# A change to a kernel

A Trainium2 kernel in raw Bass. Each change is traced through the code before it is run; then its result is given, and at the end why.

## The inputs

From the reference program:

~~~python
D_MODEL = 1024
BATCH = 1
SEQ = 512
DEPTH = 1
DEC_BATCH = 1
DEC_SEQ = 1024
PAST_LEN = 128
HEAD_DIM = 64
N_HEADS = D_MODEL // HEAD_DIM
A_HEADS = N_HEADS // 2
A_KV_HEADS = 2
A_GROUP = A_HEADS // A_KV_HEADS
A_RADIUS = 128
B_HEADS = N_HEADS - A_HEADS
B_DILATIONS = ((128, 1), (512, 4), (2048, 16))
A_WIDTH = A_HEADS * HEAD_DIM
A_KV_WIDTH = A_KV_HEADS * HEAD_DIM
B_WIDTH = B_HEADS * HEAD_DIM
MIX_WIDTH = A_WIDTH + B_WIDTH
IN_WIDTH = A_WIDTH + 2 * A_KV_WIDTH + 3 * B_WIDTH
N_EXPERTS = 16
N_GROUPS = 4
EXPERTS_PER_GROUP = N_EXPERTS // N_GROUPS
TOP_K = 2
D_EXPERT = 256
D_SHARED = 256
DEEPNORM_ALPHA = (2 * DEPTH) ** 0.25
DEEPNORM_BETA = (8 * DEPTH) ** -0.25
LN_EPS = 1e-5
RMS_EPS = 1e-6
kernel_name = "hybrid_bidir_window_dilated_moe_encoder"
_drawn_inputs = setup_inputs
def setup_inputs(seed: int = 0) -> dict:
    key = jax.random.key(seed)
    ks = jax.random.split(key, 22)
    nrm = jax.random.normal
    f32 = jnp.float32
    col_scale = jnp.concatenate([
        jnp.ones((A_WIDTH + A_KV_WIDTH,), f32),
        jnp.full((A_KV_WIDTH,), DEEPNORM_BETA, f32),
        jnp.ones((2 * B_WIDTH,), f32),
        jnp.full((B_WIDTH,), DEEPNORM_BETA, f32)])
    return {
        "x_prompt": nrm(ks[0], (BATCH, SEQ, D_MODEL), f32),
        "x_sample": nrm(ks[1], (DEC_BATCH, DEC_SEQ, D_MODEL), f32),
        "w_in": nrm(ks[2], (DEPTH, D_MODEL, IN_WIDTH), f32) * D_MODEL ** -0.5 * col_scale,
        "sink_a": nrm(ks[3], (DEPTH, A_HEADS), f32),
        "norm_a": 1.0 + 0.02 * nrm(ks[4], (DEPTH, A_WIDTH), f32),
        "norm_b": 1.0 + 0.02 * nrm(ks[5], (DEPTH, B_WIDTH), f32),
        "w_out": nrm(ks[6], (DEPTH, MIX_WIDTH, D_MODEL), f32) * MIX_WIDTH ** -0.5 * DEEPNORM_BETA,
        "ln1_g": 1.0 + 0.02 * nrm(ks[7], (DEPTH, D_MODEL), f32),
        "ln1_b": 0.02 * nrm(ks[8], (DEPTH, D_MODEL), f32),
        "w_router": nrm(ks[9], (D_MODEL, N_EXPERTS), f32) * D_MODEL ** -0.5,
        "router_bias": 0.01 * nrm(ks[10], (N_EXPERTS,), f32),
        "w_gate": nrm(ks[11], (DEPTH, N_EXPERTS, D_MODEL, D_EXPERT), f32) * D_MODEL ** -0.5,
        "w_up": nrm(ks[12], (DEPTH, N_EXPERTS, D_MODEL, D_EXPERT), f32) * D_MODEL ** -0.5,
        "w_down": nrm(ks[13], (DEPTH, N_EXPERTS, D_EXPERT, D_MODEL), f32) * D_EXPERT ** -0.5 * DEEPNORM_BETA,
        "ws_gate": nrm(ks[14], (DEPTH, D_MODEL, D_SHARED), f32) * D_MODEL ** -0.5,
        "ws_up": nrm(ks[15], (DEPTH, D_MODEL, D_SHARED), f32) * D_MODEL ** -0.5,
        "ws_down": nrm(ks[16], (DEPTH, D_SHARED, D_MODEL), f32) * D_SHARED ** -0.5 * DEEPNORM_BETA,
        "ln2_g": 1.0 + 0.02 * nrm(ks[17], (DEPTH, D_MODEL), f32),
        "ln2_b": 0.02 * nrm(ks[18], (DEPTH, D_MODEL), f32),
    }
def setup_inputs(seed=0):
    import zlib
    import numpy as np
    out = dict(_drawn_inputs(seed))
    spreads = {}
    factors = {}
    for name, (base, spread) in spreads.items():
        noise = np.random.default_rng([zlib.crc32(name.encode()), seed]).standard_normal(out[name].shape)
        drawn = base * np.exp(spread * noise) if base else spread * noise
        out[name] = __import__('jax').numpy.asarray(drawn.astype(out[name].dtype))
    for name, factor in factors.items():
        out[name] = (out[name] * factor).astype(out[name].dtype)
    return out
~~~

## The kernel

This version passes the check below. Parts that the changes do not touch are left out, as marked.

~~~python
import numpy as np
import concourse.bass as bass
from concourse import mybir
from contextlib import ExitStack
FP32 = mybir.dt.float32
FP32R = mybir.dt.float32r
I32 = mybir.dt.int32
U32 = mybir.dt.uint32
ALU = mybir.AluOpType
ACT = mybir.ActivationFunctionType
AX = mybir.AxisListType
P = 128
D = 1024
KD = D // P
SEQS = ((0, 512), (512, 1024))
TOKENS = 1536
TILES = TOKENS // P
HD = 64
PAIRS = 4
OW = HD + 2
# ... lines 21 to 28 left out
ST = 256
EARLY = 3
LATE = TOKENS // ST - EARLY
RT = 224
# ... lines 33 to 40 left out
UNITS = 72
BLOCK = 8
GT = 512
# ... lines 44 to 59 stand in the diff
    slopes = np.exp2(-8.0 * h / 16).astype(np.float32)
    p = np.arange(P)[:, None]
    hd8 = np.float32(8.0)
    def table(step, ok, slope, mult=None):
        t = -slope * np.abs(step).astype(np.float32)
        if mult is not None:
            t = t + np.log(np.maximum(mult, 1)).astype(np.float32)
# ... lines 67 to 77 left out
    row = np.zeros((P, 512), np.float32)
    row[:, 0:128] = np.eye(P)
    row[:, 128:256] = np.arange(P)[:, None] < np.arange(P)[None, :]
    row[:, 256:384] = np.arange(P)[None, :]
    row[:, 384:384 + COLS] = np.arange(COLS)[None, :]
    row[:, 446:446 + TILES] = np.arange(TILES)[None, :] * P + np.arange(P)[:, None] - TOKENS
    row[:, 458:462] = 3 - np.arange(4)[None, :]
    row[:, 462] = np.arange(P)
    return {"tab_a": tab_a, "tab_1": tab_1, "tab_2": tab_2, "const": row}
def encoder_layer(nc, x, w_in, sink, norm_a, norm_b, w_out, ln1_g, ln1_b, w_router, router_bias,
# ... lines 88 to 90 left out
    vb1_d = nc.dram_tensor("vb1_scratch", (TOKENS, 512), FP32, kind="Internal").ap()
    o_d = nc.dram_tensor("o_scratch", (TOKENS, 3 * PAIRS * 2 * OW), FP32, kind="Internal").ap()
    x1_d = nc.dram_tensor("x1_scratch", (TOKENS, D), FP32, kind="Internal").ap()
    acc_d = nc.dram_tensor("acc_scratch", (TOKENS + 2 * P, D), FP32, kind="Internal").ap()
    wo_d = nc.dram_tensor("wo_scratch", (P, 2 * KD * D), FP32, kind="Internal").ap()
    ctx = ExitStack()
    with ctx:
        def isb(name, *shape):
            return ctx.enter_context(nc.sbuf_tensor(name, list(shape), I32))
        def cut(tensor):
            at = [0]
# ... lines 102 to 124 left out
        gains = take(KD)
# ... lines 126 to 140 left out
        def split_pair(stack, name, words):
            return [stack.enter_context(nc.sbuf_tensor(name + part, [P, words], FP32R))
# ... lines 143 to 145 left out
        def plain(a):
            return a.bitcast(FP32)
        GU = KD * 2 * DE
        with ExitStack() as phase:
# ... lines 150 to 159 left out
            with ExitStack() as part:
                wv_hi, wv_lo = split_pair(part, "w_v", KD * 640)
                a_work = part.enter_context(nc.sbuf_tensor("a_work", [P, 3 * D + KD * 640], FP32))
# ... lines 163 to 168 left out
                wo_raw = [take(D) for _ in range(2)]
                wo_s = [take(D) for _ in range(2)]
            KA_t = phase.enter_context(nc.sbuf_tensor("KA", [P, 2 * TOKENS], FP32R))
# ... lines 172 to 175 left out
            KB_t = phase.enter_context(nc.sbuf_tensor("KB", [P, 2 * TOKENS], FP32R))
            Q1_t = phase.enter_context(nc.sbuf_tensor("Q1", [P, 4 * GT], FP32R))
            KA, KB = (t[:].rearrange("p (h n) -> p h n", h=2) for t in (KA_t, KB_t))
# ... lines 179 to 191 left out
        with ExitStack() as phase:
            w_o_t = phase.enter_context(nc.sbuf_tensor("w_o", [P, 2 * KD * D], FP32R))
            w_o = w_o_t[:].rearrange("p (k s n) -> p k s n", s=2, n=D)
            oT_hi, oT_lo = split_pair(phase, "oT", 2 * D)
            xr_t = phase.enter_context(nc.sbuf_tensor("xr", [P, 2 * D], FP32))
            xr = xr_t[:].rearrange("p (s n) -> p s n", s=2)
            phase.enter_context(nc.sbuf_tensor("raw_d_space", [P, 2 * D], FP32))
            phase.enter_context(nc.sbuf_tensor("Q4_space", [P, 2 * GT], FP32))
# ... lines 200 to 224 left out
        with ExitStack() as phase:
            phase.enter_context(nc.sbuf_tensor("xg2_space", [P, 8 * D], FP32))
# ... lines 227 to 278 left out
        ctx.enter_context(nc.sbuf_tensor("spare", [P, 512], FP32))
        raw_gu_t = ctx.enter_context(nc.sbuf_tensor("raw_gu", [P, GU], FP32))
        raw_gu = raw_gu_t[:].rearrange("p (k f) -> p k f", f=2 * DE)
        rows0 = raw_gu_t[:, 0:2 * D].rearrange("p (h d) -> p h d", d=D)
# ... lines 283 to 296 left out
        bank = [ctx.enter_context(nc.psum_tensor(f"bank{b}", [P, 512], FP32)) for b in range(8)]
# ... lines 298 to 310 left out
        S = {n: ctx.enter_context(nc.semaphore(n)) for n in names}
# ... lines 312 to 325 left out
        for g in range(3):
            s0, L = SEQS[g > 0]
            nb = L // P
            for half in range(2):
                hp = slice(HD * half, HD * half + HD)
                for t in range(4):
# ... lines 332 to 335 left out
                    rows = [(64 if m in (0, nb) else P) for m in (j, j + 1)]
# ... lines 337 to 365 left out
        HEAD = [(0, 0, 8, 0, 4), (2, 0, 3, 5, 7), (1, 0, 8, 8, 12), (2, 3, 8, 13, 18)]
        PLAN = proj_plan(HEAD + [(3, 0, 8, 19, 23), (4, 0, 8, 24, 29), (5, 0, 8, 31, 40), (6, 0, 8, 41, 51), (7, 0, 8, 52, 61),
                                 (8, 0, 8, 62, 71)])
        PLAN_LAST = proj_plan(HEAD + [(3, 0, 8, 19, 22), (4, 0, 8, 23, 28), (5, 0, 8, 30, 46)])
# ... lines 370 to 384 left out
        def hidden(a, n):
            rows = RT if EARLY <= n < LATE0 else ST
# ... lines 387 to 393 left out
        def _(sp):
# ... lines 395 to 444 left out
            def store_v(t):
                sp.wait_ge(S["v_ready"], t + 1)
                sp.dma_start(vb_t[t], vst[:, t % 2, :]).then_inc(vb_st[t % 2], 16)
                for b in range(2):
                    rows = vb1_d[P * t + 64 * b:P * t + 64 * b + 64]
                    sp.dma_start(rows.rearrange("(r s) d -> s r d", r=4), vst[64 * b:64 * b + 64, t % 2, :])\
                      .then_inc(vb_st[t % 2], 16)
            def dup(n, what, g, slot, keys):
                wait("proj_ready", n + 1)
                cols = slice(GT * g, GT * g + GT)
                for half in range(2):
                    rows = slice(HD * half, HD * half + HD)
                    for part in range(2):
                        src = plain(stage[part][rows, :])
                        if what == "k":
                            sp.dma_start(plain(keys[HD * part:HD * part + HD, half, cols]), src)\
                              .then_inc(S["dup_done"], 16)
                        else:
# ... lines 463 to 482 stand in the diff
                sp.dma_start(rbias, router_bias.partition_broadcast(P)).then_inc(S["wr_loaded"], 16)
                for c in range(2):
                    sp.dma_start(nsink[:, c:8:2], sink[4 * c:4 * c + 4].partition_broadcast(P),
                                 allow_slow_non_contiguous=True).then_inc(S["wr_loaded"], 16)
                for c in range(2):
                    sp.dma_start(gains[HD * c:HD * c + HD, 0:4],
                                 norm_a[256 * c:256 * c + 256].rearrange("(i p) -> p i", p=HD),
                                 allow_slow_non_contiguous=True).then_inc(S["gains_ld"], 16)
                sp.dma_start(gains[:, 4:8], norm_b.rearrange("(k p) -> p k", p=P),
# ... lines 492 to 494 left out
            load_w(KA0, KA0 + HD)
            for t in range(4, TILES):
                store_v(t - 4)
# ... lines 498 to 523 stand in the diff
            load_qb(0, 3)
            def store_o(b, i):
                kind, g = BLOCKS[b]
                wait("o_ready", i * 18 + 2 * b + 2)
                rows = o_d[GT * g:GT * g + GT, bass.ds(i * (2 * OW) + 2 * PAIRS * kind * OW, 2 * OW)]
                rows = rows.rearrange("(s r) e -> s r e", r=4) if kind == 2 else rows.rearrange("(t p) e -> p t e", p=P)
                sp.dma_start(rows, ost[b % 3].rearrange("p t h e -> p t (h e)")).then_inc(o_st[b % 3], 16)
            def dup_pair(n, i):
                what, g, slot = PROJ[n]
                dup(PRE + GROUPS * i + n, what, g, slot, KB)
# ... lines 534 to 537 left out
            def pair(i, last):
                if i == 0:
                    dup(PRE - 1, "k", 0, None, KB)
                else:
                    wait("qk_made", i * UNITS + 1)
                    dup(GROUPS * i + (PRE - 1), "q", 1, 1, None)
# ... lines 544 to 599 left out
                if last:
                    wait("qk_made", i * UNITS + 68)
                    sp.dma_start(ln1g, ln1_g.partition_broadcast(P)).then_inc(S["ln1_loaded"], 16)
                    sp.dma_start(ln1b, ln1_b.partition_broadcast(P)).then_inc(S["ln1_loaded"], 16)
# ... lines 604 to 616 left out
            def c_step(t, s, ok):
                if ok(2) and not (isinstance(t, int) and t < 2):
                    sp.wait_ge(S["merged"], t + 1)
                    sp.dma_start(odt[s], od_t[t + 2]).then_inc(od_ld[s], 16)
                if ok(1):
                    sp.wait_ge(S["res_done"], t)
                    sp.dma_start(xr[:, 1 - s, :], x_t[t + 1]).then_inc(xr_ld[1 - s], 16)
# ... lines 624 to 635 left out
            for q in range(EARLY):
# ... lines 637 to 646 left out
                sp.dma_start(slab[:] if q else rows0, x1_two[q]).then_inc(S["rows_ld"], 16)
# ... lines 648 to 701 left out
        def _(pe):
            def transposes(src, banks, sem, rows=P):
# ... lines 704 to 707 left out
            def three(o, w_hi, w_lo, x_hi, x_lo, first, last):
                nc.tensor.matmul(o, w_hi, x_hi, start=first, stop=False)
                nc.tensor.matmul(o, w_hi, x_lo, start=False, stop=False)
                return nc.tensor.matmul(o, w_lo, x_hi, start=False, stop=last)
# ... lines 712 to 731 left out
            for k in range(KD):
                pe.wait_ge(S["wv_made"], k + 1)
# ... lines 734 to 750 left out
            for n in range(PRE):
# ... lines 752 to 754 left out
                if n >= 2:
                    pe.wait_ge(S["proj_ready"], n - 1)
# ... lines 757 to 775 left out
            def pT(u, i, last):
                kind, half, q_hi, q_lo, k, n, tab, v = kinds[u]
                pe.wait_ge(S["exp_done"], i * UNITS + u + 1)
                at = [sum(r for r, _ in v[:c]) for c in range(len(v))]
                for c in sorted(range(len(v)), key=lambda c: -v[c][0]):
                    r = v[c][0]
                    end = nc.tensor.transpose(bank[2 + u % 2][0:r, P * c:P * c + P],
                                              prob[:, u % 2, at[c]:at[c] + r], ident)
                end.then_inc(S["pT_made"], 1)
            def pv(u, i):
# ... lines 786 to 791 left out
                o = bank[4 + (u // 4) % 2][:, HD * (u % 4):HD * (u % 4) + HD]
                for c, (r, rows) in enumerate(v):
                    end = nc.tensor.matmul(o, probT[0:r, u % 2, P * c:P * c + P], rows,
# ... lines 795 to 797 left out
            def proj_steps(g, i, last):
                for n, k in (PLAN_LAST if last else PLAN).get(g, []):
                    if k == 0:
                        pe.wait_ge(S["proj_ready"], GROUPS * i + (PRE + (1 if n == 1 else 0 if n == 2 else n - 1)))
                        if n in (1, 6, 7):
                            pe.wait_ge(S["wq_lo"], i * 6 + (8, 10, 12)[(1, 6, 7).index(n)])
                    what, group, slot = PROJ[n]
# ... lines 805 to 837 stand in the diff
            qk(0, 0, False)
            qk(1, 0, False)
            pT(0, 0, False)
# ... lines 841 to 845 left out
            def dxt(src, half, q, n):
                if n >= LATE0:
                    pe.wait_ge(S["late_ld"], 32 * (n - LATE0 + 1))
                elif n >= EARLY:
                    pe.wait_ge(S["g_ld"], (q - (EARLY - 1)) * 32)
                elif n == 1:
                    pe.wait_ge(S["rows1_ld"], 16)
                else:
                    pe.wait_ge(S["rows_ld"], 16 * (n // 2 + 1))
                if n == EARLY and half:
                    pe.wait_ge(S["hx_made"], EARLY)
                    transposes(src[:, half, :], bank[0:2], S["xgT_made"], R1)
                    return
                if n > 0 or half:
                    pe.wait_ge(S["xg_lo"], 2 * q + half)
                else:
                    pe.wait_ge(S["oT_lo"], TILES)
                if n == EARLY and half == 0:
                    pe.wait_ge(S["table_ready"], 1)
                transposes(src[:, half, :], bank[5:7] if n == 0 else bank[2:4], S["xgT_made"],
                           half_rows(n, half))
            def op(t, s, first=False, between=None):
                pe.wait_ge(S["oT_lo"], t + 1)
                if not first:
                    pe.wait_ge(S["res_done"], t)
                order = [(k, c) for k in range(KD) for c in range(2)]
                if between is not None:
                    order.sort(key=lambda kc: kc[1])
                for k, c in order:
                    if between is not None and (k, c) == (0, 1):
                        between()
                    a, b = s * D + k * P, 512 * c
                    last = three(bank[c][:], oT_hi[:, a:a + P], oT_lo[:, a:a + P],
                                 w_o[:, k, 0, b:b + 512], w_o[:, k, 1, b:b + 512], k == 0, k == KD - 1)
                last.then_inc(S["op_made"], 1)
# ... lines 881 to 885 left out
            def rt(t, first=False):
                pe.wait_ge(S["x1T_ready"], t + 1)
                if not first:
                    pe.wait_ge(S["lg_ready"], t)
                for k in range(KD):
                    last = nc.tensor.matmul(bank[4][:, 0:NE], x1T[:, k, :], w_rt[:, k, :],
# ... lines 892 to 916 stand in the diff
                    c_step(2 * i + 4 + s, s, lambda d: True, 4)
            for t in range(TILES - 2, TILES):
                c_step(t, t % 2, lambda d, t=t: 0 <= t + d < TILES, t)
            def dgu(q, s, n, after=None):
# ... lines 921 to 925 left out
                else:
                    pe.wait_ge(S["res_done"], TILES)
                w_hi, w_lo = (whole(w, 2 * DE) for w in w_gu[gu_slot(s, n)])
                x_hi, x_lo = (whole(w, 2 * P) for w in xg_of(n))
                for f in range(4):
                    if f == 2 and n > 0:
                        pe.wait_ge(S["hx_made"], q)
                    rows = RT if EARLY <= n < LATE0 else ST
                    o = bank[f // 2][:, ST * (f % 2):ST * (f % 2) + rows]
                    for k in range(KD):
                        last = three(o, w_hi[:, k, P * f:P * f + P], w_lo[:, k, P * f:P * f + P],
                                     x_hi[:, k, 0:rows], x_lo[:, k, 0:rows], k == 0, k == KD - 1)
# ... lines 938 to 941 left out
            def ddn(q, s, half, n):
# ... lines 943 to 950 left out
                rows = half_rows(n, half)
# ... lines 952 to 1037 left out
        def _(act):
            def copy(o, i):
                return nc.scalar.activation(o, i, ACT.Copy)
# ... lines 1041 to 1063 left out
                    copy(w[0][:, 512 * c:512 * c + 512], raw_w_t[:, 512 * c:512 * c + 512])\
                      .then_inc(S["wq_hi"], 1)
            def wo_high(k):
# ... lines 1067 to 1077 stand in the diff
            for k in range(KD):
                act.wait_ge(S[f"wv_ld{k}"], 32)
                copy(wv_hi[:, 640 * k:640 * k + 640], raw_v[:, k, :]).then_inc(S["wv_hi"], 1)
            for t in range(TILES):
                if 1 <= t < TILES - 1:
                    xt(t + 1)
                vproj(t)
                if t == 4:
# ... lines 1086 to 1093 stand in the diff
            for n in range(PRE - 1):
                if n in (1, 2, 3):
                    act.wait_ge(S["dup_done"], 64 * n)
# ... lines 1097 to 1109 left out
            def exps(u, i, last):
                act.wait_ge(S["biased"], i * UNITS + u + 1)
                n, o = kinds[u][5], ost[u // BLOCK % 3][:, u % 4, kinds[u][1], :]
                nc.scalar.activation(prob[:, u % 2, 0:n], prob[:, u % 2, 0:n], ACT.Exp, scale=-1.0,
                                     bias=o[:, HD:HD + 1], accum_out=o[:, HD + 1:HD + 2])\
                  .then_inc(S["exp_done"], 1)
            def results(q, i):
                act.wait_ge(S["pv_made"], i * 18 + q + 1)
                copy(ost[q // 2 % 3][:, :, q % 2, 0:HD],
                     bank[4 + q % 2][:, 0:4 * HD].rearrange("p (t e) -> p t e", e=HD)).then_inc(S["o_ready"], 1)
# ... lines 1120 to 1127 stand in the diff
                    if g == (0 if i else 2):
                        act.wait_ge(S["dup_done"], 64 * (i * 3 + (4 if i else 3)))
                        act.wait_ge(S["dup_q"], 128 * (i * 6 + (1 if i else 2)))
                        proj_high(GROUPS * i + PRE - 1, FIRST_BANK[PRE - 1], i == 0)
                    for n in range(LAST_GROUPS if last else GROUPS - 1):
                        if end[n] == g - 1:
                            stage_free(n, i)
                            proj_high(GROUPS * i + (PRE + n), (PROJ_BANK_LAST if last else PROJ_BANK)[n], PROJ[n][0] == "k")
                    if g in splits(last):
                        m = splits(last)[g]
                        w_split(3 * i + (3 + m), (w_q, w_k, w_q)[m])
                    if (at := unit_at(g + 2, i, last)) is not None:
# ... lines 1140 to 1148 stand in the diff
                        if g == SQUARES[t]:
                            squares(t, t % 2, x1s[:, 1, 0:512])
                        if g == SCALED[t]:
# ... lines 1152 to 1165 left out
            def scaled(t, s):
                act.wait_ge(S["rms_rstd"], t + 1)
                for h in range(2):
                    last = nc.scalar.activation(om_of(t, s)[:, 512 * h:512 * h + 512], om_of(t, s)[:, 512 * h:512 * h + 512],
                                                ACT.Copy, scale=rms[:, s, h:h + 1])
# ... lines 1171 to 1174 left out
            def high(dst, at, step, banks, sem, rows=P):
                view = dst[:].rearrange("p (k c) -> p k c", c=step)[:, at // step:at // step + KD,
                                                                  at % step:at % step + rows]
                copy(view[:, 0:4, :], banks[0][:].rearrange("p (k c) -> p k c", c=P)[:, :, 0:rows])
                copy(view[:, 4:8, :], banks[1][:].rearrange("p (k c) -> p k c", c=P)[:, :, 0:rows]).then_inc(sem, 1)
            def oT_high(t, s, banks=bank[5:7]):
                act.wait_ge(S["oT_made"], t + 1)
                high(oT_hi, s * D, P, banks, S["oT_hi"])
# ... lines 1183 to 1188 left out
            def store_x1(t, s):
                act.wait_ge(S["x1_ready"], t + 1)
                act.dma_start(x1_t[t], x1s[:, s, :]).then_inc(S["x1_st1" if s else "x1_st0"], 16)
            def xg_high(q, half, n, banks=bank[2:4]):
                act.wait_ge(S["xgT_made"], 2 * q + half + 1)
# ... lines 1194 to 1200 stand in the diff
                    lg(t - 4)
                if ok(-3):
                    x1t(t - 3)
                if ok(2):
                    norm(t + 2, s)
                if n == TILES - 1:
                    xg_high(0, 0, 0, bank[5:7])
                if ok(-1) and ok(0):
                    store_x1(t - 1, 1 - s)
            def gu_high(n_k, k, w):
                nc.scalar.activation(w[0][:, bass.ds(k * 512, 512)], raw_gu.rearrange("p k f -> p (k f)")
                                     [:, bass.ds(k * 512, 512)], ACT.Copy).then_inc(S["wg_hi"], 1)
            x1_t = x1_d.rearrange("(t p) d -> t p d", p=P)
            exps(0, 0, False)
            exps(1, 0, False)
# ... lines 1216 to 1227 stand in the diff
                for s in range(2):
                    c_step(2 * i + 4 + s, s, lambda d: True)
                    gu_high(0, 2 * i + 2 + s, gu1)
            for t in range(TILES - 2, TILES):
                c_step(t, t % 2, lambda d, t=t: 0 <= t + d < TILES, t)
# ... lines 1233 to 1242 left out
            def dn_split(q, n):
                if n == 0:
                    act.wait_ge(S["wd_ld"], 16)
                    act.wait_ge(S["res_done"], TILES)
# ... lines 1247 to 1252 left out
            def y_rows(q, half):
# ... lines 1254 to 1258 left out
                rows = half_rows(EARLY, half)
# ... lines 1260 to 1352 left out
        def _(dve):
# ... lines 1354 to 1360 left out
            def xt(t):
                dve.wait_ge(S["xs_hi"], t + 1)
                for c in range(2):
                    hi, lo = (xT[:, t // 4, part, 4 * c:4 * c + 4, P * (t % 4):P * (t % 4) + P] for part in range(2))
                    last = V.tensor_tensor(lo, bank[2 * (t % 2) + c][:].rearrange("p (k c) -> p k c", c=P),
                                           plain(hi), ALU.subtract)
                last.then_inc(S["xts_ready"], 1)
            def w_split(n, w):
                for c in range(2):
                    dve.wait_ge(S["wq_hi"], n * 2 + (c + 1))
                    V.tensor_tensor(w[1][:, 512 * c:512 * c + 512], raw_w_t[:, 512 * c:512 * c + 512],
                                    plain(w[0][:, 512 * c:512 * c + 512]), ALU.subtract).then_inc(S["wq_lo"], 1)
            def proj_low(n, b, mod4):
# ... lines 1374 to 1376 left out
                V.tensor_tensor(lo, sums, plain(hi), ALU.subtract).then_inc(S["proj_ready"], 1)
            xt(0)
            xt(1)
            for k in range(KD):
                dve.wait_ge(S["wv_hi"], k + 1)
                V.tensor_tensor(wv_lo[:, 640 * k:640 * k + 640], raw_v[:, k, :],
                                plain(wv_hi[:, 640 * k:640 * k + 640]), ALU.subtract).then_inc(S["wv_made"], 1)
            def wo_low(k):
# ... lines 1385 to 1398 stand in the diff
                proj_low(n, FIRST_BANK[n], False)
                if n == 2:
                    w_split(2, w_k)
            def bias(u, i, last):
                kind, half, q_hi, q_lo, k, n, tab, v = kinds[u]
# ... lines 1404 to 1409 left out
                V.tensor_tensor_reduce(out=prob[:, u % 2, 0:n], in0=bank[u % 2][:, 0:n], in1=tab,
                                       scale=-(HD ** -0.5), scalar=BIG, op0=ALU.add, op1=ALU.min,
                                       accum_out=ost[u // BLOCK % 3][:, u % 4, half, HD:HD + 1])\
                 .then_inc(S["biased"], 1)
            def pT(u, i):
# ... lines 1415 to 1418 left out
                else:
                    for c, (r, _) in enumerate(v):
# ... lines 1421 to 1423 left out
            def pair(i, last):
                end = group_end(PLAN_LAST if last else PLAN)
                for g in range(UNITS):
                    if (at := unit_at(g + 2, i, last)) is not None:
                        bias(*at)
                    if (at := unit_at(g + 1, i, last)) is not None:
                        pT(*at[0:2])
                    if g == (0 if i else 2):
                        proj_low(GROUPS * i + PRE - 1, FIRST_BANK[PRE - 1], i == 0)
                    for n in range(LAST_GROUPS if last else GROUPS - 1):
                        if end[n] == g - 1:
                            proj_low(GROUPS * i + (PRE + n), (PROJ_BANK_LAST if last else PROJ_BANK)[n], PROJ[n][0] == "k")
# ... lines 1436 to 1448 stand in the diff
                                dve.wait_ge(S["wr_loaded"], 64)
                                V.tensor_scalar(nsink, nsink, -1.0, None, ALU.mult)
                                dve.drain()
# ... lines 1452 to 1457 left out
            def low(dst, hi, at, step, banks, sem, rows=P):
                dv, hv = (a[:].rearrange("p (k c) -> p k c", c=step)[:, at // step:at // step + KD,
                                                                   at % step:at % step + rows]
                          for a in (dst, hi))
                for c in range(2):
                    last = V.tensor_tensor(dv[:, 4 * c:4 * c + 4, :],
                                           banks[c][:].rearrange("p (k c) -> p k c", c=P)[:, :, 0:rows],
                                           plain(hv[:, 4 * c:4 * c + 4, :]), ALU.subtract)
                last.then_inc(sem, 1)
            def oT_low(t, s, banks=bank[5:7]):
                dve.wait_ge(S["oT_hi"], t + 1)
                low(oT_lo, oT_hi, s * D, P, banks, S["oT_lo"])
            def residual(t, s, n, banks=bank[0:2]):
                dve.drain()
                dve.wait_ge(S["op_made"], t + 1)
                dve.wait_ge(xr_ld[s], n)
                for c in range(2):
                    last = V.scalar_tensor_tensor(res[:, 512 * c:512 * c + 512], xr[:, s, 512 * c:512 * c + 512],
                                                  ALPHA, banks[c][:], ALU.mult, ALU.add)
                last.then_inc(S["res_done"], 1)
            def ln1_stats(t, s):
                dve.drain()
                for c in range(2):
                    V.bn_stats(bst[:, c, :], res[:, 512 * c:512 * c + 512])
                dve.drain()
                V.bn_aggr(mv[:, s, :], bst.rearrange("p a b -> p (a b)")).then_inc(S["ln_var"], 1)
            def ln1_apply(t, s, n):
                dve.wait_ge(S["ln_rstd"], t + 1)
                if n is not None:
                    dve.wait_ge(x1_st[s], n)
                    dve.wait_ge(S["x1T_made"], t - 1)
                V.scalar_tensor_tensor(res, res, mv[:, s, 0:1], ln1g, ALU.subtract, ALU.mult)
                dve.drain()
                V.scalar_tensor_tensor(x1s[:, s, :], res, rstd[:, s, :], ln1b, ALU.mult, ALU.add)\
                 .then_inc(S["x1_ready"], 1)
            def heads(s):
                return odt[s].rearrange("p (k h e) -> p k h e", k=3, e=OW)
            def merge_max(t, s, n):
# ... lines 1496 to 1502 left out
                V.tensor_tensor(mD[:, 3, :], mM[:, 0, :], nsink, ALU.subtract).then_inc(S["merge_need"], 1)
            def merge_factors(t, s):
                dve.wait_ge(S["merge_exp"], t + 1)
                V.tensor_tensor(mL, mD[:, 0:3, :], heads(s)[:, :, :, HD + 1], ALU.mult)
# ... lines 1507 to 1512 left out
                V.tensor_tensor(mW[:, 0:2, :], mD[:, 0:2, :], mR, ALU.mult)
                V.tensor_tensor(mW[:, 2, :], mD[:, 2, :], mR[:, 1, :], ALU.mult)
                dve.drain()
            def merge_rows(t, s, parts=(0, 1, 2)):
                o2 = junk2.rearrange("p (h e) -> p h e", e=HD)
                if 0 in parts:
                    V.tensor_tensor(om_of(t, s)[:, 512:1024].rearrange("p (h e) -> p h e", e=HD), heads(s)[:, 1, :, 0:HD],
                                    mW[:, 1, :].unsqueeze(2).to_broadcast([P, 8, HD]), ALU.mult)
                if 1 in parts:
                    V.tensor_tensor(o2, heads(s)[:, 2, :, 0:HD],
                                    mW[:, 2, :].unsqueeze(2).to_broadcast([P, 8, HD]), ALU.mult)
                if 2 in parts:
                    V.tensor_tensor(om_of(t, s)[:, 0:512].rearrange("p (h e) -> p h e", e=HD), heads(s)[:, 0, :, 0:HD],
                                    mW[:, 0, :].unsqueeze(2).to_broadcast([P, 8, HD]), ALU.mult)
                    dve.drain()
                    V.tensor_tensor(om_of(t, s)[:, 512:1024], om_of(t, s)[:, 512:1024], junk2, ALU.add).then_inc(S["merged"], 1)
            def xg_low(q, half, n, banks=bank[2:4]):
                dve.wait_ge(S["xg_hi"], 2 * q + half + 1)
                hi, lo = xg_of(n)
# ... lines 1532 to 1559 stand in the diff
                    c_step(2 * i + 4 + s, s, i + 2, lambda d: True)
            for t in range(TILES - 2, TILES):
                c_step(t, t % 2, t // 2, lambda d, t=t: 0 <= t + d < TILES, t)
            def gu_split(q, s, n):
                flat = raw_gu.rearrange("p k f -> p (k f)")
                w_hi, w_lo = w_gu[gu_slot(s, n)]
                for k in range(KD):
                    w = slice(512 * k, 512 * k + 512)
                    dve.wait_ge(S["wg_hi"], (q - (EARLY - 1)) * KD + (k + 1))
                    V.tensor_tensor(w_lo[:, w], flat[:, w], plain(w_hi[:, w]), ALU.subtract)\
                     .then_inc(S["wg_lo"], 1)
            def dn_split(q, n):
                flat = raw_d.rearrange("p k n -> p (k n)")
                for c in range(4):
                    w = slice(512 * c, 512 * c + 512)
                    dve.wait_ge(S["wd_hi"], c + 1 if n == 0 else (q - (EARLY - 1)) * 4 + (c + 1))
                    V.tensor_tensor(wd_lo[:, w], flat[:, w], plain(wd_hi[:, w]), ALU.subtract)\
                     .then_inc(S["wd_lo"], 1)
            def add_shared(q, tile, half):
# ... lines 1579 to 1583 left out
                for c in range(2):
                    b = base[:, 2 * tile + half, 512 * c:512 * c + 512]
                    last = V.scalar_tensor_tensor(b, bank[4 + 2 * half + c][:], 1.0 / ALPHA, b, ALU.mult, ALU.add)
# ... lines 1587 to 1591 left out
            def h_low(q, s, n):
                dve.wait_ge(S["h_hi"], q + 1)
                V.tensor_tensor(hidden(h_lo[:, s * 512:s * 512 + 512], n), hidden(hx[:, s, :], n),
                                hidden(plain(h_hi[:, s * 512:s * 512 + 512]), n), ALU.subtract).then_inc(S["h_lo"], 1)
# ... lines 1596 to 1654 left out
            def route_groups():
# ... lines 1656 to 1662 left out
                V.scalar_tensor_tensor(flat(msk[:, 0:TILES, :]).rearrange("p (n f) -> p n f", f=4),
                                       flat(grank).unsqueeze(2).to_broadcast([P, TILES * NGRP, 4]), 0.5,
                                       flat(rank).rearrange("p (n f) -> p n f", f=4),
                                       ALU.is_lt, ALU.mult).then_inc(S["cum_need"], 1)
# ... lines 1667 to 1770 left out
            def z_out(t):
                if t == Z_ORDER[0]:
                    dve.wait_ge(S["ln2_loaded"], 32)
                dve.wait_ge(S["z_rstd"], Z_ORDER.index(t) + 1)
# ... lines 1775 to 1830 left out
        def _(pool):
# ... lines 1832 to 1836 left out
            def c_step(t, s, ok, k=None):
                if ok(2):
                    pool.wait_ge(S["squares"], t + 3)
                    rsqrt(rms[:, s, :], ssq[:, s, :], eps_rms).then_inc(S["rms_rstd"], 1)
                if ok(-1):
                    pool.wait_ge(S["ln_var"], t)
                    rsqrt(rstd[:, 1 - s, :], mv[:, 1 - s, 1:2], eps_ln).then_inc(S["ln_rstd"], 1)
                if k is not None:
                    pool.wait_ge(S["wg_hi"], k + 1)
                    w = bass.ds(k * 512, 512)
                    G.tensor_tensor(gu1[1][:, w], raw_gu.rearrange("p k f -> p (k f)")[:, w],
                                    plain(gu1[0][:, w]), ALU.subtract).then_inc(S["wg_lo"], 1)
            def place_queries(i, g, last):
                slot, u = Q[(3 + g) % 2], i * UNITS + 24 + 16 * g
                for half in range(2):
# ... lines 1852 to 1855 left out
                        pool.wait_ge(S["q_placed"], 6 * i + 2 * g + 1)
                    for part in range(2):
                        to = (slot[:, 0] if half else Q4)[:, part, :]
# ... lines 1859 to 1864 stand in the diff
                        for t in (-2, -1):
                            c_step(t, t % 2, lambda d: d == 2)
                    place_queries(i, g, i == PAIRS - 1)
            for t in range(4):
                c_step(t, t % 2, lambda d, t=t: 0 <= t + d < TILES, t - 2 if t >= 2 else None)
            with pool.Fori(0, TILES // 2 - 3) as i:
                for s in range(2):
                    c_step(2 * i + 4 + s, s, lambda d: True, 2 * i + 2 + s)
            for t in range(TILES - 2, TILES + 1):
                c_step(t, t % 2, lambda d, t=t: 0 <= t + d < TILES)
# ... lines 1875 to 1877 left out
            def gather(q):
# ... lines 1879 to 1882 left out
                for h in range(2):
                    rows = half_rows(EARLY, h)
                    G.indirect_dma_start(out=xg[0:rows, h, :], out_offset=None, in_=x1_d,
                                         in_offset=bass.IndirectOffsetOnAxis(ap=idc[0:rows, h:h + 1].bitcast(U32),
# ... lines 1887 to 1890 left out
            def add_to_tokens(q):
# ... lines 1892 to 1900 left out
                for half in range(2):
                    pool.wait_ge(S["y_read0" if half == 0 else "y_read1"], q + 1)
                    pool.sem_inc(S["stores_begun"], 1)
                    rows = half_rows(EARLY, half)
# ... lines 1905 to 1927 left out
            for n, t in enumerate(Z_ORDER):
                if t in Z_BN:
                    pool.wait_ge(S["z_bn"], Z_BN.index(t) + 1)
                else:
                    pool.wait_ge(S["z_var"], Z_ACT.index(t) + 1)
# ... lines 1933 to 1959 left out
~~~

## The check

Each version is built for the chip and then run in the instruction-level simulator with its race detector on. The run must end, and the outputs must be finite and agree with the reference within bounds. A version can fail by a data race, a semaphore race, a deadlock, NaN or inf, wrong values, a read of memory that it has not written, or a refusal by the build. The simulator fills memory that was never written with NaN and refuses most reads of bytes that still belong to an earlier tile.

## Change 1, to the kernel above

~~~diff
--- before.py
+++ after.py
@@ -44,16 +44,16 @@
 PRE = 6
 GROUPS = 9
 LAST_GROUPS = 6
-WO_LOADS = (14, 16, 18, 20, 31, 33, 35, 37)
-MERGES = (46, 51, 56, 61)
-SQUARES = (51, 56, 61, 66)
-SCALED = (53, 58, 67, 70)
-OT_UNITS = (55, 67)
-OP_PLAN = {58 + n // 2: tuple((0, m) for m in (n, n + 1)) for n in range(0, 16, 2)}
-OP_PLAN.update({69 + n // 2: tuple((1, m) for m in (n, n + 1)) for n in range(0, 6, 2)})
-OP_REST = 6
-RES_UNIT = 66
-EARLY_OP = 2
+WO_LOADS = range(13, 45)
+MERGES = (46, 54, 62)
+SQUARES = (51, 59, 67)
+SCALED = (53, 61, 69)
+OT_UNIT, OT1_UNIT = 55, 71
+OP_UNIT = 58
+OP_UNITS = 14
+WARM = range(35, 55)
+WARM_BANK = 6
+WO_TILES = (3, 4, 5, 6, 7, 8, 9, 10)
 BIG = 3.0e38
 def constants():
     h = np.arange(1, 17, dtype=np.float32)
@@ -463,20 +463,6 @@
                             for other in range(2):
                                 sp.dma_start(plain(Q[slot][HD * other:HD * other + HD, half, part, :]), src)\
                                   .then_inc(S["dup_q"], 16)
-            def load_wo(k):
-                if k == 0:
-                    sp.wait_ge(S["wv_made"], KD)
-                if k > 1:
-                    sp.wait_ge(S["wo_lo"], 2 * k - 2)
-                for c in range(2):
-                    row = 256 * c + HD * k if k < 4 else P * k + HD * c
-                    sp.dma_start(wo_raw[k % 2][HD * c:HD * c + HD, :], w_out[row:row + HD])\
-                      .then_inc(S["wo_ld1" if k % 2 else "wo_ld0"], 16)
-            def store_wo(k):
-                sp.wait_ge(S["wo_lo"], 2 * k + 2)
-                for part in range(2):
-                    sp.dma_start(wo_d[:, (2 * k + part) * D:(2 * k + part + 1) * D], wo_s[part])\
-                      .then_inc(S["wo_st"], 16)
             def load_small():
                 sp.dma_start(cst[:, P:512], const[:, P:512]).then_inc(S["c_loaded"], 16)
                 sp.dma_start(w_rt, w_router.rearrange("(k p) e -> p k e", p=P)).then_inc(S["wr_loaded"], 16)
@@ -498,26 +484,17 @@
                 load_x(t)
                 if t == 4:
                     load_small()
-                if t >= 7:
-                    store_wo(t - 7)
-                if t >= 5:
-                    load_wo(t - 5)
                 if t == 8:
                     load_qa(0, 1)
             for t in range(TILES - 4, TILES):
                 store_v(t)
-                if t == TILES - 4:
-                    store_wo(5)
-                    load_wo(7)
-                if t == TILES - 3:
-                    store_wo(6)
-            store_wo(7)
             load_kb(0, 2)
             for s in range(2):
                 sp.wait_ge(vb_st[s], 48 * (TILES // 2) + 16)
             sp.dma_start(tA, tab_a[0]).then_inc(S["ta_loaded"], 16)
             sp.dma_start(t1, tab_1[0]).then_inc(S["t1_loaded"], 16)
             sp.dma_start(t2, tab_2[0]).then_inc(S["t2_loaded"], 16)
+            sp.wait_ge(S["wo_st"], 32 * KD)
             for n in range(PRE - 1):
                 what, g = FIRST[n]
                 dup(n, what, g, g, KA)
@@ -805,33 +782,38 @@
                     proj(w_q if what == "q" else w_k, group, k, (PROJ_BANK_LAST if last else PROJ_BANK)[n])
             def ot(t, s, banks=bank[5:7]):
                 pe.wait_ge(S["om_ready"], t + 1)
-                if isinstance(t, int) and t == 1:
-                    pe.wait_ge(S["res_done"], 1)
-                if not isinstance(t, int) or t > 3:
+                if not isinstance(t, int) or t > 2:
                     pe.wait_ge(S["oT_lo"], t)
                 transposes(om_of(t, s), banks, S["oT_made"])
-            def op_early(t, n):
+            def op_first(n):
                 k, c = n % KD, n // KD
                 if n == 0:
-                    pe.wait_ge(S["oT_lo"], t + 1)
-                if t == 0 and n in (0, 4):
-                    pe.wait_ge(S["wo_back1" if n else "wo_back0"], 64)
-                a = t * D + k * P
-                last = three(bank[6 + c][:], oT_hi[:, a:a + P], oT_lo[:, a:a + P],
+                    pe.wait_ge(S["oT_lo"], 1)
+                if n in (0, 4):
+                    pe.wait_ge(S["wo_back1" if n else "wo_back0"], 256)
+                last = three(bank[6 + c][:], oT_hi[:, k * P:k * P + P], oT_lo[:, k * P:k * P + P],
                              w_o[:, k, 0, 512 * c:512 * c + 512], w_o[:, k, 1, 512 * c:512 * c + 512],
                              k == 0, k == KD - 1)
                 if n == 2 * KD - 1:
                     last.then_inc(S["op_made"], 1)
+            def warm(i, count):
+                pe.wait_ge(S["proj_ready"], GROUPS * i + PRE + 5)
+                for c in range(count):
+                    nc.tensor.matmul(bank[WARM_BANK][:], KB[:, 0, 0:P], KB[:, c, 0:GT], start=True, stop=True)
             def pair(i, last):
                 for g in range(UNITS):
                     if (at := unit_at(g + 2, i, last)) is not None:
                         qk(*at)
                     proj_steps(g, i, last)
-                    if last and g in OT_UNITS:
+                    if last and g in WARM:
+                        warm(i, 1 if PLAN_LAST.get(g) else 2)
+                    if last and g == OT_UNIT:
                         pe.wait_ge(S["proj_ready"], PRE + GROUPS * i + LAST_GROUPS)
-                        ot(OT_UNITS.index(g), OT_UNITS.index(g), bank[6:8])
-                    for t, n in OP_PLAN.get(g, ()) if last else ():
-                        op_early(t, n)
+                        ot(0, 0, bank[6:8])
+                    if last and OP_UNIT <= g < OP_UNIT + OP_UNITS:
+                        op_first(g - OP_UNIT)
+                    if last and g == OT1_UNIT:
+                        ot(1, 1, bank[0:2])
                     if (at := unit_at(g + 1, i, last)) is not None:
                         pT(*at)
                     pv(g, i)
@@ -892,25 +874,21 @@
                                             start=k == 0, stop=k == KD - 1)
                 last.then_inc(S["lg_made"], 1)
             def c_step(t, s, ok, n):
-                op(t, s, n == EARLY_OP, (lambda: dxt(rows0, 1, 0, 0)) if n == TILES - 1 else None)
+                op(t, s, n == 1, (lambda: dxt(rows0, 1, 0, 0)) if n == TILES - 1 else None)
                 if ok(-2):
-                    if n == EARLY_OP:
-                        pe.wait_ge(S["oT_lo"], 4)
                     x1t(t - 2, s, n == 2)
                 if ok(2):
-                    if n == EARLY_OP:
-                        pe.wait_ge(S["res_done"], 2)
+                    if n == 1:
+                        pe.wait_ge(S["res_done"], 1)
                     ot(t + 2, s)
                 if n == TILES - 2:
                     dxt(rows0, 0, 0, 0)
                 if ok(-3):
                     rt(t - 3, n == 3)
-            for n in range(OP_REST, 2 * KD):
-                if n == 3 * KD // 2:
-                    ot(2, 0, bank[4:6])
-                op_early(1, n)
-            ot(3, 1, bank[2:4])
-            for t in range(EARLY_OP, 4):
+            for n in range(OP_UNITS, 2 * KD):
+                op_first(n)
+            ot(2, 0, bank[4:6])
+            for t in range(1, 4):
                 c_step(t, t % 2, lambda d, t=t: 0 <= t + d < TILES, t)
             with pe.Fori(0, TILES // 2 - 3) as i:
                 for s in range(2):
@@ -1067,11 +1045,9 @@
                 if k == 0:
                     act.wait_ge(S["gains_ld"], 48)
                 act.wait_ge(S["wo_ld1" if k % 2 else "wo_ld0"], 32 * (k // 2) + 32)
-                if k > 0:
-                    act.wait_ge(S["wo_st"], 32 * k)
                 for c in range(2):
                     w = slice(512 * c, 512 * c + 512)
-                    nc.scalar.activation(wo_s[0][:, w].bitcast(FP32R), wo_raw[k % 2][:, w], ACT.Copy,
+                    nc.scalar.activation(wo_s[k % 2][:, w].bitcast(FP32R), wo_raw[k % 2][:, w], ACT.Copy,
                                          scale=gains[:, k:k + 1]).then_inc(S["wo_hi"], 1)
             xt(0)
             xt(1)
@@ -1086,8 +1062,8 @@
                     w_split(0, w_k)
                 if t == 9:
                     w_split(1, w_q)
-                if t >= 4:
-                    wo_high(t - 4)
+                if t in WO_TILES:
+                    wo_high(WO_TILES.index(t))
             def proj_high(n, b, mod4):
                 act.wait_ge(S["proj_made"], n + 1)
                 copy(*by_place(stage[0][:], bank[b][:], mod4)).then_inc(S["proj_hi"], 1)
@@ -1120,8 +1096,8 @@
             def wo_back(k):
                 if k == 0:
                     act.wait_ge(S["wo_st"], 32 * KD)
-                at = slice(2 * k * D, 2 * k * D + 2 * D)
-                act.dma_start(plain(w_o_t[:, at]), wo_d[:, at]).then_inc(S["wo_back1" if k >= 4 else "wo_back0"], 16)
+                at = slice(512 * k, 512 * k + 512)
+                act.dma_start(plain(w_o_t[:, at]), wo_d[:, at]).then_inc(S["wo_back1" if k >= 16 else "wo_back0"], 16)
             def pair(i, last):
                 end = group_end(PLAN_LAST if last else PLAN)
                 for g in range(UNITS):
@@ -1140,9 +1116,10 @@
                         exps(*at)
                     if last and g in WO_LOADS:
                         wo_back(WO_LOADS.index(g))
-                    if last and g - 1 in OT_UNITS:
-                        t = OT_UNITS.index(g - 1)
-                        oT_high(t, t, bank[6:8])
+                    if last and g == OT_UNIT + 1:
+                        oT_high(0, 0, bank[6:8])
+                    if last and g == OT1_UNIT:
+                        oT_high(1, 1, bank[0:2])
                     for t, m in enumerate(MERGES if last else ()):
                         if g == m + 1:
                             merge_exp(t)
@@ -1194,7 +1171,7 @@
                 high(xg_of(n)[0], half * P, 2 * P, banks, S["xg_hi"], half_rows(n, half))
             def c_step(t, s, ok, n=4):
                 if ok(1):
-                    oT_high(t + 1, 1 - s, bank[2:4] if n == EARLY_OP else bank[5:7])
+                    oT_high(t + 1, 1 - s, bank[4:6] if n == 1 else bank[5:7])
                 if ok(2):
                     merge_exp(t + 2)
                 if ok(-4):
@@ -1216,12 +1193,11 @@
             for i in range(PAIRS):
                 pair(i, i == PAIRS - 1)
             act.wait_ge(S["o_ready"], 18 * PAIRS)
-            oT_high(2, 0, bank[4:6])
-            store_x1(0, 0)
+            c_step(1, 1, lambda d: d < 3 and d >= -1, 1)
             act.wait_ge(S["wg_ld0"], 32)
             act.wait_ge(S["wg_ld1"], 32)
             act.wait_ge(S["y_zeroed"], 32)
-            for t in range(EARLY_OP, 4):
+            for t in range(2, 4):
                 c_step(t, t % 2, lambda d, t=t: 0 <= t + d < TILES, t)
                 gu_high(0, t - 2, gu1)
             with act.Fori(0, TILES // 2 - 3) as i:
@@ -1385,14 +1361,14 @@
                 for c in range(2):
                     w = slice(512 * c, 512 * c + 512)
                     dve.wait_ge(S["wo_hi"], 2 * k + c + 1)
-                    V.scalar_tensor_tensor(wo_s[1][:, w].bitcast(FP32R), wo_raw[k % 2][:, w], gains[:, k:k + 1],
-                                           wo_s[0][:, w], ALU.mult, ALU.subtract).then_inc(S["wo_lo"], 1)
+                    V.scalar_tensor_tensor(wo_raw[k % 2][:, w].bitcast(FP32R), wo_raw[k % 2][:, w], gains[:, k:k + 1],
+                                           wo_s[k % 2][:, w], ALU.mult, ALU.subtract).then_inc(S["wo_lo"], 1)
             for t in range(2, TILES):
                 xt(t)
                 if t == 6:
                     w_split(0, w_k)
-                if t >= 5:
-                    wo_low(t - 5)
+                if t - 1 in WO_TILES:
+                    wo_low(WO_TILES.index(t - 1))
             w_split(1, w_q)
             wo_low(KD - 1)
             for n in range(PRE - 1):
@@ -1436,13 +1412,10 @@
                     if g in splits(last):
                         m = splits(last)[g]
                         w_split(3 * i + (3 + m), (w_q, w_k, w_q)[m])
-                    if last and g - 1 in OT_UNITS:
-                        t = OT_UNITS.index(g - 1)
-                        oT_low(t, t, bank[6:8])
-                    if last and g == RES_UNIT:
-                        residual(0, 0, 16, bank[6:8])
-                    if last and g == RES_UNIT + 1:
-                        ln1_stats(0, 0)
+                    if last and g == OT_UNIT + 1:
+                        oT_low(0, 0, bank[6:8])
+                    if last and g == OT1_UNIT:
+                        oT_low(1, 1, bank[0:2])
                     for t, m in enumerate(MERGES if last else ()):
                         if g == m:
                             if t == 0:
@@ -1532,28 +1505,28 @@
                 low(lo, hi, half * P, 2 * P, banks, S["xg_lo"], half_rows(n, half))
             def c_step(t, s, m, ok, n=4):
                 if ok(-1):
-                    residual(t - 1, 1 - s, (m + s) * 16, bank[6:8] if n == EARLY_OP else bank[0:2])
+                    residual(t - 1, 1 - s, (m + s) * 16, bank[6:8] if n == 1 else bank[0:2])
                 if ok(2):
                     merge_max(t + 2, s, m * 16 + 32)
                 if ok(1):
-                    oT_low(t + 1, 1 - s, bank[2:4] if n == EARLY_OP else bank[5:7])
+                    oT_low(t + 1, 1 - s, bank[4:6] if n == 1 else bank[5:7])
                 if ok(2):
                     merge_factors(t + 2, s)
                     merge_rows(t + 2, s)
                 if n == TILES - 1:
                     xg_low(0, 0, 0, bank[5:7])
+                if n == 1:
+                    dve.wait_ge(S["ln1_loaded"], 32)
                 if ok(-1):
                     ln1_stats(t - 1, 1 - s)
                     ln1_apply(t - 1, 1 - s, None if isinstance(t, int) and t < 3 else (m + s - 1) * 16)
+            dve.wait_ge(S["wo_st"], 32 * KD)
             bias(0, 0, False)
             bias(1, 0, False)
             pT(0, 0)
             for i in range(PAIRS):
                 pair(i, i == PAIRS - 1)
-            oT_low(2, 0, bank[4:6])
-            dve.wait_ge(S["ln1_loaded"], 32)
-            ln1_apply(0, 0, None)
-            for t in range(EARLY_OP, 4):
+            for t in range(1, 4):
                 c_step(t, t % 2, t // 2, lambda d, t=t: 0 <= t + d < TILES, t)
             with dve.Fori(0, TILES // 2 - 3) as i:
                 for s in range(2):
@@ -1859,6 +1832,21 @@
                         end = G.tensor_copy(to.rearrange("c (r s) -> c r s", r=4),
                                             plain(slot[:, half, part, :]).rearrange("c (s r) -> c r s", r=4))
                     end.then_inc(S["q_placed"], 1)
+            def load_wo(k):
+                for c in range(2):
+                    row = 256 * c + HD * k if k < 4 else P * k + HD * c
+                    pool.dma_start(wo_raw[k % 2][HD * c:HD * c + HD, :], w_out[row:row + HD])\
+                        .then_inc(S["wo_ld1" if k % 2 else "wo_ld0"], 16)
+            pool.wait_ge(S["wv_made"], KD)
+            load_wo(0)
+            load_wo(1)
+            for k in range(KD):
+                pool.wait_ge(S["wo_lo"], 2 * k + 2)
+                for part, rows in enumerate((wo_s[k % 2], wo_raw[k % 2])):
+                    pool.dma_start(wo_d[:, (2 * k + part) * D:(2 * k + part + 1) * D], rows).then_inc(S["wo_st"], 16)
+                if k + 2 < KD:
+                    pool.wait_ge(S["wo_st"], 32 * k + 32)
+                    load_wo(k + 2)
             for i in range(PAIRS):
                 for g in range(3):
                     if i == PAIRS - 1 and g == 2:
~~~

### Trace

**Step 1. Inventory.**
- Constants: `WO_LOADS` becomes 32 units, three `MERGES`, `OT_UNIT`, `OT1_UNIT`, `OP_UNIT`, `WARM`, `WO_TILES = (3, …, 10)`.
- SP: `load_wo` and `store_wo` leave; a wait for `wo_st` ≥ 32·KD is added before the `dup` loop.
- PE: `op_early` becomes `op_first` (banks 6, 7), `warm` writes bank 6, `ot(1)` goes to banks 0:2, `c_step` starts at t = 1.
- ACT: `wo_high` writes `wo_s[k % 2]` without its `wo_st` wait and runs on `WO_TILES`; `wo_back` moves 512 columns; `oT_high(1)` reads banks 0:2; `c_step(1)` is added.
- DVE: `wo_low` writes into `wo_raw[k % 2]` in place; its call condition changes; the early residual leaves; a `wo_st` wait precedes `bias`.
- Pool: loads and stores w_out itself, using `wo_ld0`/`wo_ld1`, `wo_lo`, `wo_st`.

**Step 2. Pool loop semaphores.** The loop waits for `wo_lo` ≥ 2k+2, issues two stores that each add 16 to `wo_st`, waits for `wo_st` ≥ 32k+32, then calls `load_wo(k + 2)`. At k = 0: `wo_lo` ≥ 2, `wo_st` reaches 32, load 2 starts. At k = 5: `wo_st` ≥ 192, load 7. At k = 6 there is no wait, so stores 6 and 7 can be in flight together; the only later waits ask for 32·KD = 256, the full total, so a mixture cannot satisfy them early. `wo_ld0` receives 32 per even load, and load 2 starts only after store 0, so the ACT wait `32 * (k // 2) + 32` is exact. The Trainium skill's DMA page says that only the full count shows that data landed, and these waits ask for it.

**Step 3. Does ACT overwrite `wo_s[k % 2]` while store k−2 reads it?** The removed line is `act.wait_ge(S["wo_st"], 32 * k)`. For k = 2, ACT waits for `wo_ld0` ≥ 64, which needs load 2, issued after `wo_st` ≥ 32, that is, after both stores of k = 0. For k = 7, load 7 follows `wo_st` ≥ 192, so store 5 has ended. For k = 0, 1 the slots are fresh. The load wait closes it.

**Step 4. First load.** `pool.wait_ge(S["wv_made"], KD)` replaces the same wait on SP. `wo_raw` is carved by `take` in lines partly left out; `raw_v` has then been read by ACT (`wv_hi`) and DVE (`wv_made`). Nothing printed contradicts this.

**Step 5. The calls of `wo_high`.** ACT runs t = 0..11, and `if t in WO_TILES` gives t = 3 → k = 0, t = 6 → k = 3, t = 10 → k = 7. Eight calls, `wo_hi` ends at 16.

**Step 6. The calls of `wo_low`.** DVE runs `for t in range(2, TILES)`, t = 2..11, with `if t - 1 in WO_TILES: wo_low(WO_TILES.index(t - 1))`.
- t = 2, 3: t−1 is 1, 2, no call.
- t = 4: index(3) = 0. t = 8: index(7) = 4.
- t = 11: index(10) = 7, so `wo_low(7)` runs inside the loop.

After the loop the unchanged lines are `w_split(1, w_q)` and `wo_low(KD - 1)`. KD = 8, so `wo_low(7)` runs again. Previously the loop covered t = 5..11, k = 0..6, and the tail supplied k = 7; now the tail is a ninth call. Is it harmless?

**Step 7. What the ninth call does.** Its wait is `wo_hi` ≥ 2·7+c+1 = 15, 16, which the first call already met. It computes `wo_raw[1] * gains[:, 7:8] - wo_s[1]` into `wo_raw[1]`. The first call left the low part there, so the new content is lo·gain − hi, close to −hi. In the earlier form the output was a separate `wo_s[1]` and a repeat would have rewritten the same values; the in-place output removes that.

**Step 8. Is it ordered against the Pool store?** The first `wo_low(7)` brings `wo_lo` to 16. Pool at k = 7 then passes `wo_lo` ≥ 2·7+2 = 16 and issues the store of `wo_raw[1]` to columns 15·D..16·D of `wo_d`. The second call's DVE instructions wait on `wo_hi` alone, not on `wo_st`. Between the two calls DVE executes only `w_split(1, w_q)`, which waits for `wq_hi` ≥ 3, 4; ACT issues those two copies at t = 9, before its `wo_high(7)` at t = 10, so they do not hold DVE back until the store ends. The DVE wait `wo_st` ≥ 32·KD stands later, before `bias(0, 0, False)`. Thus the DMA's read and the DVE's write of the same 4 KiB per partition have nothing between them. The store has a fixed cost of about 2 µs by the Trainium skill's DMA page, longer than one split of two 512-word instructions, so overlap is also probable in time.

**Step 9. Semaphore consequence.** `wo_lo` ends at 18 instead of 16. No printed wait exceeds 16, and all increments come from DVE, so this adds no hang and no ambiguous wait.

**Step 10. Deadlock on the new ring?** ACT's `wo_high(k)` at tile k+3 needs store k−2, hence `wo_low(k - 2)` at DVE tile k+2. DVE's `xt(k + 2)` needs ACT's `xt(k + 2)`, issued at ACT tile k+1, earlier. No cycle. The SP and DVE waits for 256 are met by sixteen stores.

**Step 11. PE banks late.** `ot(1, 1, bank[0:2])` at g = 71 follows `pT(71)`, issued at g = 70, which waits for `exp_done` of unit 71, itself after `bias` read bank 1. That order holds. `op(1)` into banks 0:2 waits for `oT_lo` ≥ 2. `op_first` into bank 6 waits for `oT_lo` ≥ 1, after banks 6:8 were read. `warm` on bank 6 at g = 35..54 overlaps projection 5 (units 30..44), whose `PROJ_BANK_LAST` is left out. `ot(2, 0, bank[4:6])` against the last `results` copies rests on lines 841 to 845, left out.

**Step 12. `wo_back`.** 32 loads of 512 columns cover 16384 = 2·KD·D. Sixteen go to each semaphore, giving 256, which matches `pe.wait_ge(..., 256)`. Closed.

**Step 13. Weighing.** The certain fault is the repeated `wo_low(7)`: it executes on every schedule, is unordered with the Pool's store of `wo_raw[1]`, and is met during the first phase. Wrong weights for the last k-block would follow if the race went unreported, but the race detector should meet the overlapping access first. Forecast: a data race on `wo_raw[1]` between DVE and the Pool DMA.

Verdict before the run: it fails with a data race (chance of passing: 4 in 100).

### Result

The version failed with a data race.

~~~text
RaceCondition: Single-core race (core 0)
READ(a_work) without proper synchronization with prior op WRITE(a_work) which is DVE instruction #55, but this READ is only synchronized with DVE instructions through #50.
Prior Instruction I-9632 : DVE TensorScalarPtr wait:S[wo_hi]>=15 out=[dt.float32r@a_work_set+4096:[[8192, 128], [1, 512]]] in=[dt.float32@a_work_set+4096:[[8192, 128], [1, 512]], dt.float32@keep_set+863:[[1089, 128], [1, 1]], dt.float32@a_work_set+6144:[[8192, 128], [1, 512]]] op0=AluOpType.mult reverse0=False op1=AluOpType.subtract reverse1=False apply_transpose=False is_tensor_scalar_addr=False is_scalar_tensor_tensor=True is_tensor_tensor_scan=False negate_second_output=False  update:S[wo_lo]++1
Current Instruction I-9640 : DVE TensorScalarPtr wait:S[wo_hi]>=15 out=[dt.float32r@a_work_set+4096:[[8192, 128], [1, 512]]] in=[dt.float32@a_work_set+4096:[[8192, 128], [1, 512]], dt.float32@keep_set+863:[[1089, 128], [1, 1]], dt.float32@a_work_set+6144:[[8192, 128], [1, 512]]] op0=AluOpType.mult reverse0=False op1=AluOpType.subtract reverse1=False apply_transpose=False is_tensor_scalar_addr=False is_scalar_tensor_tensor=True is_tensor_tensor_scan=False negate_second_output=False  update:S[wo_lo]++1
~~~

## Trying a fix

Steps 6 and 7 found it. The message shows its DVE side: I-9632 and I-9640 are both `wo_low(7)`, c = 0 (`wo_hi` 15); the repeat reads `wo_raw[1]` (`a_work` 4096), which #55 wrote in place, while synchronised only through #50. The tail call must go.

~~~diff
--- before.py
+++ after.py
@@ -1371,5 +1371,4 @@
                     wo_low(WO_TILES.index(t - 1))
             w_split(1, w_q)
-            wo_low(KD - 1)
             for n in range(PRE - 1):
                 proj_low(n, FIRST_BANK[n], False)
~~~

The loop still makes eight calls, k = 0 to 7, so `wo_lo` ends at 16, just what Pool's last wait asks, and nothing rewrites `wo_raw[1]` before or during its store. `w_split(1, w_q)` keeps its place. The risk is a later fault that this one hid: `wo_back` now passes column 8192 at unit 29 instead of 31, and the banks of `warm` and `ot(2)` rest on left-out lines. A pass is somewhat more likely than not. Chance of passing: 64 in 100.

The patched version passed the check.

The pass confirms that the repeated call was the only fault that this check meets; the patched version was not run on a chip. Deleting the call cures the fault, and with it the unordered rewrite of `wo_raw[1]` beside the Pool's store. It adds no wait and gives up no part of the change. The risks that the forecast named, at `wo_back`, `warm` and `ot(2)`, did not show in the simulator.

## Why change 1 failed

The rule, in the message and on the Trainium skill's Vector engine page, is that program order alone does not make a same-engine read-after-write safe. Before the change the tail was the only call for k = 7, and its output went to `wo_s[1]`, not to an input.

On a chip (not run) the named pair may be harmless: the page measured that one intervening DVE op removes the stale read, and `w_split(1, w_q)` stands between. The extra write can still do harm: it replaces the low part by lo·gain − hi, unordered with the Pool store, which may carry it to `wo_d`.

The trace in hindsight. Steps 6 and 7 decided it, and their count and arithmetic hold.

Step 13 is false in "between DVE and the Pool DMA" and in the detector meeting that access first: the message names one DVE instruction's write and a later DVE instruction's read of the same words. Step 7 saw that read, but no step tested its order against the first call's write.

The second hazard, in step 8, is real by the code. The patched version's pass also settles, for the simulator, the doubts of steps 4 and 11, which rested on left-out lines.

To carry over. When a loop's range is shifted and its body made in place, count the calls including any tail call left behind. Test a repeated call for a same-engine read of its own earlier output, as well as for conflicts with other engines.
